# A change to a kernel

A Trainium2 kernel in Tile. Each change is traced through the code before it is run; then its result is given, and at the end why.

## The inputs

From the reference program:

~~~python
D_MODEL = 1024
BATCH = 1
SEQ = 512
DEPTH = 2
PLE_DIM = 256
HEAD_DIM = 64
SB_WIDTH = D_MODEL // 4
SB_HEADS = SB_WIDTH // HEAD_DIM
MLA_WIDTH = D_MODEL // 2
MLA_HEADS = MLA_WIDTH // HEAD_DIM
MLA_NOPE_DIM = 64
MLA_ROPE_DIM = 32
MLA_V_DIM = HEAD_DIM
MLA_Q_RANK = 384
MLA_KV_RANK = 256
CONV_WIDTH = D_MODEL // 4
CONV_K = 3
MIX_WIDTH = SB_WIDTH + MLA_WIDTH + CONV_WIDTH
IN_SIZES = (SB_WIDTH, SB_WIDTH, SB_WIDTH,
            MLA_Q_RANK, MLA_KV_RANK, MLA_ROPE_DIM,
            CONV_WIDTH, CONV_WIDTH, CONV_WIDTH)
IN_WIDTH = sum(IN_SIZES)
D_FF = 2816
Q_BLOCK = 128
ROPE_BASE = 10000.0
EPS = 1e-6
NEG_INF = -1e30
N_HEADS_A = 12
N_KV_A = 4
IDX_HEADS = 8
IDX_DIM = 64
IDX_ROPE_DIM = 32
TOPK_MAX = 256
DIL_PATTERNS = ((128, 1), (512, 4), (2048, 16))
HEADS_PER_DIL = 4
N_MEM_HEADS = 4
MEM_TOKENS = 256
D_FF_2 = ((8 * D_MODEL // 3 + 255) // 256) * 256
BLK = 128
ROPE_THETA = 10000.0
NEG = -1e30
A_IN = sum(A_SIZES)
B_IN = sum(B_SIZES)
def setup_inputs(seed=0):
    out = dict(first_inputs(seed))
    for name, value in second_inputs(seed + 1).items():
        if name != "x":
            out[name + "_2"] = value
    return out
def setup_inputs(seed=0):
    import zlib
    import numpy as np
    out = dict(_drawn_inputs(seed))
    spreads = {}
    factors = {'g_mla_q': 6.565,
     'g_mla_kv': 4.512,
     'g_ple_pre': 3.488,
     'l0_norm_mix_2': 7.922,
     'l0_norm_mem_2': 8.0,
     'l0_norm_ffn_2': 7.766,
     'l1_norm_mix_2': 8.0,
     'l1_norm_mem_2': 22.373,
     'l1_norm_ffn_2': 21.551}
    for name, (base, spread) in spreads.items():
        noise = np.random.default_rng([zlib.crc32(name.encode()), seed]).standard_normal(out[name].shape)
        drawn = base * np.exp(spread * noise) if base else spread * noise
        out[name] = __import__('jax').numpy.asarray(drawn.astype(out[name].dtype))
    for name, factor in factors.items():
        out[name] = (out[name] * factor).astype(out[name].dtype)
    return out
~~~

## The kernel

This version passes the check below. Parts that the changes do not touch are left out, as marked.

~~~python
from contextlib import ExitStack
import concourse.bass as bass
import concourse.tile as tile
from concourse import mybir
import concourse._compat as _compat
def _quiet(msg, *args, **kwargs):
    pass
_compat.warn_once_per_call_stack = _quiet
_compat.log.warn_once_per_call_stack = _quiet
try:
    bass.log.warn_once_per_call_stack = _quiet
except Exception:
# ... lines 13 to 23 left out
FULL = (0, 512)
HALF_A = (0, 256)
HALF_B = (256, 512)
GAINS1 = ["g_ffn1_pre", "g_ffn1_post", "g_mix_pre", "g_mix_post",
          "g_ffn2_pre", "g_ffn2_post", "g_ple_pre", "g_ple_post"]
GAINS2 = ["l0_norm_mix_2", "l0_norm_mem_2", "l0_norm_ffn_2",
          "l1_norm_mix_2", "l1_norm_mem_2", "l1_norm_ffn_2", "final_norm_2"]
def gain_columns():
    cols, n = {}, 0
    for i in range(2):
# ... lines 34 to 36 left out
        cols["g_mla_q", i] = n
        n += 3
        cols["g_mla_kv", i] = n
# ... lines 40 to 46 left out
class Net:
    def __init__(self, tc, t):
        self.tc, self.nc, self.t = tc, tc.nc, t
        nc = tc.nc
        self.T, self.S, self.V, self.G = nc.tensor, nc.scalar, nc.vector, nc.gpsimd
        self.n = 0
        self.stage = "s"
        self.gcol, _ = gain_columns()
    def nm(self, s):
        self.n += 1
        return f"{self.stage}_{s}_{self.n}"
    def tl(self, role, dt=F32):
        pool, tag, bufs = self.roles[role]
        return pool.tile([128, 512], dt, tag=tag, name=self.nm(tag), bufs=bufs)
    def two(self, role):
        return self.tl(role, F32R), self.tl(role, F32R)
    def ps(self, tag):
        return self.pp.tile([128, 512], F32, tag=tag, name=self.nm(tag))
    def small(self, w=4):
        return self.pc.tile([128, w], F32, tag=f"sm{w}", bufs=48, name=self.nm("sm"))
    def g(self, name, i, k):
        c = self.gcol[name, i] + k
        return self.gt[:, c:c + 1]
    def split(self, h, l, src, scale=None, eng=None):
        if scale is None:
            self.S.copy(h, src)
            (eng or self.V).tensor_tensor(l, src, h.bitcast(F32), op=ALU.subtract)
        else:
            self.S.activation(h, src, AF.Copy, scale=scale)
            self.V.scalar_tensor_tensor(l, src, scale, h.bitcast(F32), op0=ALU.mult, op1=ALU.subtract)
    def chunk(self, src, nb, width=128):
        n = nb * width
        raw = self.pw.tile([128, 1024], F32, tag="raw", bufs=self.n_raw, name=self.nm("raw"))
        self.nc.sync.dma_start(raw[:, :n].rearrange("p (b w) -> p b w", w=width), src)
        h = self.pw.tile([128, 1024], F32R, tag="wh", bufs=self.n_w, name=self.nm("wh"))
        l = self.pw.tile([128, 1024], F32R, tag="wl", bufs=self.n_w, name=self.nm("wl"))
        self.S.copy(h[:, :n], raw[:, :n])
        self.w_eng.tensor_tensor(l[:, :n], raw[:, :n], h[:, :n].bitcast(F32), op=ALU.subtract)
        return h, l
    def fm(self, name, m):
        a = self.t[name]
        return self.chunk(a[m], a.shape[2])
    def mm3(self, out, wh, wl, xh, xl, start, stop):
        T = self.T
        T.matmul(out, wh, xh, start=start, stop=False)
        T.matmul(out, wh, xl, start=False, stop=False)
        T.matmul(out, wl, xh, start=False, stop=stop)
    def gemm_tile(self, out, w, X, r=FULL, off=0):
        h, l = w
        n = len(X)
        c0, c1 = r
# ... lines 98 to 108 stand in the diff
                    self.mm3(p[:, :256], h[:, b], l[:, b], X[k][0][:, r[0]:r[1]], X[k][1][:, r[0]:r[1]],
                             k == 0, k == len(X) - 1)
# ... lines 111 to 117 stand in the diff
            if factor is None:
                self.V.tensor_tensor(out[rows, c0:c1], ap[rows, :], by[rows, c0:c1], op=ALU.mult)
            else:
                self.V.scalar_tensor_tensor(out[rows, c0:c1], ap[rows, :], factor, by[rows, c0:c1],
                                            op0=ALU.mult, op1=ALU.mult)
    def gemm_tok(self, out, ws, X, ts, width):
        n = len(X)
        per = 1024 // width
        T = self.T
        for k in range(n):
            h, l = ws[k // per]
            b = slice((k % per) * width, (k % per + 1) * width)
            xh, xl = X[k][0][:, ts], X[k][1][:, ts]
# ... lines 131 to 151 stand in the diff
        if post != 1.0:
            rp = self.small()
            self.V.tensor_scalar(rp[:, :nb], rc[:, :nb], post, None, op0=ALU.mult)
            rc = rp
        if R is not None:
            q = self.ps(tag)
            for b in range(nb):
                self.T.matmul(q[:, b * 128:(b + 1) * 128], rc[:, b:b + 1].to_broadcast([128, 128]),
                              self.ident, start=True, stop=True)
            self.S.copy(R[:, c0:c1], q[:, :c1 - c0])
        return rc
    def new_X(self, n=8):
        return [self.two("X") for _ in range(n)]
    def split_x(self, X, gname, i, r, k):
# ... lines 166 to 179 stand in the diff
        from concourse.masks import make_identity
        self.ident = pc.tile([128, 128], F32, name="ident")
        make_identity(nc, self.ident)
        self.identb = pc.tile([128, 128], BF, name="identb")
        V.tensor_copy(self.identb, self.ident)
        self.ones = pc.tile([128, 1], F32, name="ones")
        V.memset(self.ones, 1.0)
        self.mhalf = pc.tile([128, 4], F32, name="mhalf")
        V.memset(self.mhalf, -0.5)
        _, ng = gain_columns()
        self.gt = pc.tile([128, ng], F32, name="gains")
        nc.scalar.dma_start(self.gt, self.t["gains"])
# ... lines 192 to 196 left out
        G.affine_select(m2, m, pattern=[[-1, 128]], compare_op=ALU.is_ge, fill=-NEG, base=0, channel_multiplier=1)
# ... lines 198 to 200 left out
        G.affine_select(m3, m, pattern=[[-1, 128]], compare_op=ALU.is_gt, fill=NEG, base=0, channel_multiplier=1)
# ... lines 202 to 211 left out
        self.dupr = pc.tile([128, 128], F32, name="dupr")
        V.memset(self.dupr, 0.0)
        for a in (64, 96):
            V.tensor_tensor(self.dupr[:, a:a + 32], self.ident[:, 64:96], self.ident[:, 96:128], op=ALU.add)
# ... lines 216 to 218 left out
    def table(self, pos, c, out, keep_rows=None):
        V = self.V
        col = lambda j: self.cst[:, c + j:c + j + 1]
        ang, n = self.tl("e"), self.tl("e")
        V.tensor_scalar(ang, pos, col(0), None, op0=ALU.mult)
        big = 12582912.0
        V.tensor_scalar(n, ang, 0.15915494309189535, col(1), op0=ALU.mult, op1=ALU.add)
        V.tensor_scalar(n, n, big, big, op0=ALU.add, op1=ALU.subtract)
        c1 = 6.28125
        c2 = 0.0019350051879882812
        c3 = 3.019916050195114e-07
        for cc in (c1, c2, c3):
            V.scalar_tensor_tensor(ang, n, -cc, ang, op0=ALU.mult, op1=ALU.add)
        V.tensor_scalar(ang, ang, col(2), 3.1415925, op0=ALU.add, op1=ALU.min)
        V.tensor_scalar(ang, ang, -3.1415925, None, op0=ALU.max)
        self.S.activation(ang, ang, AF.Sin)
        V.tensor_scalar(out, ang, col(3), None, op0=ALU.mult)
    def pos_rows(self, name):
        pi = self.tl("e", I32)
        src = self.t[name]
        self.nc.scalar.dma_start(pi, src.to_broadcast([128, 512]))
        pf = self.tl("e")
        self.V.tensor_copy(pf, pi)
        return pf
    def ffn_up(self, X, wname, R_fn, hid):
        V, S, G = self.V, self.S, self.G
        nf = 22
        R = None
        def finish(f, pg, pu, r):
            c0, c1 = r
            w = c1 - c0
            t = self.tl("m")
            V.tensor_tensor(t[:, c0:c1], pg[:, :w], R[:, c0:c1], op=ALU.mult)
            S.activation(t[:, c0:c1], t[:, c0:c1], AF.Silu)
            G.tensor_tensor(t[:, c0:c1], t[:, c0:c1], R[:, c0:c1], op=ALU.mult)
            a = self.tl("m")
            V.tensor_tensor(a[:, c0:c1], pu[:, :w], t[:, c0:c1], op=ALU.mult)
            self.split(hid[f][0][:, c0:c1], hid[f][1][:, c0:c1], a[:, c0:c1])
        first = 1
        done = self.gemm_start(wname, 0, 2 * first, X)
        R = R_fn()
        for r, pss in done:
            for f in range(first):
                finish(f, pss[2 * f], pss[2 * f + 1], r)
        for f in range(first, nf):
            pss = []
            for c in (2 * f, 2 * f + 1):
                w = self.fm(wname, c)
                p = self.ps("mm")
                self.gemm_tile(p, w, X)
                pss.append(p)
            finish(f, pss[0], pss[1], FULL)
    def ffn_down(self, hid, wname, consume, halves):
        a = self.t[wname]
        cuts = ((0, 8), (8, 15), (15, 22))
        for m in range(8):
            ws = [self.chunk(a[m, :, k0:k1], k1 - k0) for k0, k1 in cuts]
            for r in ((HALF_A, HALF_B) if halves and m == 7 else (FULL,)):
                p = self.ps("mm")
                c0, c1 = r
                for (k0, k1), (h, l) in zip(cuts, ws):
                    for k in range(k0, k1):
                        b = slice((k - k0) * 128, (k - k0 + 1) * 128)
                        self.mm3(p[:, :c1 - c0], h[:, b], l[:, b], hid[k][0][:, c0:c1], hid[k][1][:, c0:c1],
                                 k == 0, k == 21)
                consume(m, p, r)
    def out_tiles(self, w_fn, Y, order, consume, halves):
        todo = [(m, FULL) for m in range(8)]
        if halves:
            todo[6:] = [(m, r) for r in (HALF_A, HALF_B) for m in (6, 7)]
        ws = {}
        for m, r in todo:
            if m not in ws:
                ws[m] = w_fn(m)
            h, l = ws[m]
            p = self.ps("mm")
            c0, c1 = r
            for j, k in enumerate(order):
                b = slice(k * 128, (k + 1) * 128)
                self.mm3(p[:, :c1 - c0], h[:, b], l[:, b], Y[k][0][:, c0:c1], Y[k][1][:, c0:c1],
# ... lines 299 to 319 stand in the diff
                self.G.tensor_tensor(self.x[k][:, c0:c1], self.x[k][:, c0:c1], t[:, c0:c1], op=ALU.add)
                self.split_x(X, gname, i, r, k)
        return X
    def plain_consumer(self, X, gname, i):
        def consume(m, p, r):
            c0, c1 = r
            self.V.tensor_tensor(self.x[m][:, c0:c1], p[:, :c1 - c0], self.x[m][:, c0:c1], op=ALU.add)
            if X is not None:
                self.split_x(X, gname, i, r, m)
        return consume
    def pair(self, role):
        t = self.tl(role, F32R)
        return t[:, 0:256], t[:, 256:512]
    def softmax_rows(self, parts):
        V, S = self.V, self.S
        n = len(parts)
        mn, den, rin = self.small(), self.small(), self.small()
        pss = []
        for j, (w, emit) in enumerate(parts):
            p = self.ps("at")
            emit(p)
            V.tensor_reduce(mn[:, j:j + 1], p[:, :w], axis=AX.X, op=ALU.min)
            pss.append(p)
# ... lines 343 to 347 left out
        for j, (w, _) in enumerate(parts):
            P = self.tl("m")
            S.activation(P[:, :w], pss[j][:, :w], AF.Exp, bias=low, scale=-1.0, accum_out=den[:, j:j + 1])
            out.append(P)
        d = den[:, 0:1]
        if n > 1:
            d = den[:, 2:3]
            V.tensor_tensor(d, den[:, 0:1], den[:, 1:2], op=ALU.add)
        V.reciprocal(rin[:, 0:1], d)
        for j, (w, _) in enumerate(parts):
            S.activation(out[j][:, :w], out[j][:, :w], AF.Copy, scale=rin[:, 0:1])
        return out
    def transpose_split(self, P, nblk, dh, dl):
        p = self.ps("tr")
# ... lines 362 to 364 left out
        self.S.copy(dh, v)
        self.V.tensor_tensor(dl, v, dh.bitcast(F32), op=ALU.subtract)
    def new_pt(self, n):
        return tuple(self.pa.tile([128, n, 256], F32R, tag=f"pt{x}{n}", name=self.nm("pt" + x), bufs=self.n_pt)
                     for x in "hl")
    def y_evac(self, Y, row0, out, src0, order=None):
        h, l = Y[0][row0:row0 + 64, :], Y[1][row0:row0 + 64, :]
        src = out[src0:src0 + 64, :]
        if order is not None:
            h = h.rearrange("p (j r) -> p r j", r=order)
            l = l.rearrange("p (j r) -> p r j", r=order)
            src = src.rearrange("p (r j) -> p r j", r=order)
        self.S.copy(h, src)
        self.V.tensor_tensor(l, src, h.bitcast(F32), op=ALU.subtract)
    def causal_out(self, weights, V, vcol, Y, yrow):
        out = self.ps("out")
# ... lines 381 to 392 left out
    def causal_head(self, q, k, rows, V, vcol, Y, yrow, masks=None):
        r0, r1 = rows
        def weights(i):
            n = (i + 1) * 128
            qs = slice(i * 128, (i + 1) * 128)
            def emit(p):
                T = self.T
                T.matmul(p[:, :n], q[0][r0:r1, qs], k[0][r0:r1, :n], start=True, stop=False)
                T.matmul(p[:, :n], q[0][r0:r1, qs], k[1][r0:r1, :n], start=False, stop=False)
                if masks is None:
                    T.matmul(p[:, i * 128:n], self.identb, self.maskq, start=False, stop=False)
                else:
                    T.matmul(p[:, :n], self.identb, masks[i], start=False, stop=False)
                T.matmul(p[:, :n], q[1][r0:r1, qs], k[0][r0:r1, :n], start=False, stop=True)
# ... lines 407 to 428 stand in the diff
            self.gemm_tile(p[:, :256], self.fm(name + "_k", m), X, (0, 256))
            t = self.tl("m")
            self.V.tensor_tensor(t[:, 0:256], p[:, :256], R[:, 0:256], op=ALU.mult)
            h, l = self.pair("mem")
            self.split(h, l, t[:, 0:256])
            K.append((h, l))
        return K, self.tok_values("mem", name + "_v", X, [rc[:, 0:1], rc[:, 1:2]], 2)
    def mem_head(self, q, K, V, h, Y):
        r0 = (h % 2) * 64
        r1 = r0 + 64
        k = K[h // 2]
        out = self.ps("out")
# ... lines 441 to 455 left out
    def tok_values(self, role, name, X, cols, n_tok, first=0, step=1):
        a = self.t[name]
        ws = [self.chunk(a[first + c], 4, 256) for c in range(2)]
        res = []
        for tok in range(n_tok):
            ts = slice(tok * 128, (tok + 1) * 128) if step == 1 else slice(tok, 512, step)
            p = self.ps("mm")
            self.gemm_tok(p[:, :256], ws, X, ts, 256)
            h, l = self.pair(role)
            self.split(h, l, p[:, :256], cols[tok])
            res.append((h, l))
        return res
    def mix1(self, i, X):
        V, S, G, T = self.V, self.S, self.G, self.T
        w = f"w_in{i}"
        started = self.start_pieces(w, 0, 2, X)
        R, rcol = self.pre_stats("at")
        def proj(m):
            if m < 2:
                return started[m]
            p = self.ps("mm")
            self.gemm_tile(p, self.fm(w, m), X)
            return p
        Y = [None] * 8
        qk = []
        for m in range(4):
            p = proj(m)
            t = self.tl("e")
            self.mul_from(t, p, R, 0.125 if m < 2 else None)
            h, l = self.two("q")
# ... lines 486 to 491 stand in the diff
            r0 = (h % 2) * 64
            r1 = r0 + 64
            qh, ql = qk[h // 2]
            kh, kl = qk[2 + h // 2]
            def weights(i):
                n = (i + 1) * 128
                qs = slice(i * 128, (i + 1) * 128)
                z = self.ps("at")
                T.matmul(z[:, :n], qh[r0:r1, qs], kh[r0:r1, :n], start=True, stop=False)
                T.matmul(z[:, :n], qh[r0:r1, qs], kl[r0:r1, :n], start=False, stop=False)
                T.matmul(z[:, i * 128:n], self.identb, self.maskt, start=False, stop=False)
                T.matmul(z[:, :n], ql[r0:r1, qs], kh[r0:r1, :n], start=False, stop=True)
                w, c = self.tl("m"), self.tl("m")
                S.activation(c[:, :n], z[:, :n], AF.Sigmoid, scale=-1.0)
                S.activation(w[:, :n], z[:, :n], AF.Sigmoid)
                rev = c[:, :n][:, ::-1]
                V.tensor_tensor_scan(rev, rev, self.ones.to_broadcast([128, n]), 1.0, op0=ALU.mult, op1=ALU.mult)
# ... lines 509 to 548 stand in the diff
            V.tensor_tensor(y, pc, R, op=ALU.mult)
            ph = proj(14 + j)
            u = self.tl("e")
            V.tensor_tensor(u, ph, R, op=ALU.mult)
            G.tensor_tensor(u, u, y, op=ALU.mult)
            wc = lambda tap: self.g("w_conv", i, tap * 2 + j)
            S.activation(y, u, AF.Copy, scale=wc(2))
            V.scalar_tensor_tensor(y[:, 1:], u[:, :511], wc(1), y[:, 1:], op0=ALU.mult, op1=ALU.add)
            V.scalar_tensor_tensor(y[:, 2:], u[:, :510], wc(0), y[:, 2:], op0=ALU.mult, op1=ALU.add)
            pb = proj(10 + j)
            V.tensor_tensor(u, pb, R, op=ALU.mult)
# ... lines 560 to 565 stand in the diff
            p = self.ps("mm")
            self.gemm_tok(p, [vw], ckv, slice(tok * 128, (tok + 1) * 128), 512)
            h, l = self.two("q")
            self.split(h, l, p)
            vm.append((h, l))
        kw = self.chunk(self.t[f"w_ukv_k{i}"], 8)
        pk, qw = [None], [None]
        def prepare(h):
            pair, o = divmod(h, 2)
            if o == 0:
                pk[0] = self.ps("mm")
                self.gemm_tile(pk[0], kw, ckv, FULL, pair * 2)
                qw[0] = self.chunk(self.t[f"w_uq{i}"][pair], 6)
            kh, kl = self.two("X")
# ... lines 580 to 587 stand in the diff
            V.tensor_tensor(t, pq, tab, op=ALU.mult)
            qh, ql = self.two("X")
            self.split(qh, ql, t, None, G)
            return (qh, ql), (kh, kl)
        heads = [prepare(h) for h in range(2)]
        for h in range(8):
            if h + 2 < 8:
                heads.append(prepare(h + 2))
            if h % 2 == 0:
                Y[2 + h // 2] = self.two("vs" if h < 4 else "X")
            self.causal_head(*heads[h], (0, 128), vm, h * 64, Y[2 + h // 2], h % 2 * 64)
        return Y
    def rope_tile(self, p, RC, RS, half, role, order=None, scale=None):
        V, T = self.V, self.T
# ... lines 602 to 604 left out
        q = self.ps("mm")
        T.matmul(q, self.perm[half], b, start=True, stop=True)
        V.tensor_tensor(a, q, a, op=ALU.add)
        h, l = self.two(role)
        if order is None:
            self.split(h, l, a, scale)
        else:
            self.split(h.rearrange("p (r j) -> p r j", r=order), l.rearrange("p (r j) -> p r j", r=order),
                       a.rearrange("p (j r) -> p r j", r=order), scale)
        return h, l
    def rope_tables(self, pos, c, R, ones=()):
        C, Sn = self.tl("tb"), self.tl("tb")
        self.table(pos, c, C)
        self.table(pos, c + 4, Sn)
        for a, b in ones:
            self.V.memset(C[a:b, :], 1.0)
        self.G.tensor_tensor(C, C, R, op=ALU.mult)
        self.G.tensor_tensor(Sn, Sn, R, op=ALU.mult)
        return C, Sn
    def mem_queries(self, p, R):
        t = self.tl("e")
        self.mul_from(t, p, R, -0.125)
        h, l = self.two("q")
        self.split(h, l, t, None, self.G)
        return h, l
    def mix2a(self, X, mem):
        V, S, G, T = self.V, self.S, self.G, self.T
        started = self.start_pieces("l0_w_in", 0, 2, X)
        R, rcol = self.pre_stats("at")
        IC, IS = self.rope_tables(self.pos_rows("positions_2"), 4, R, ones=((32, 64), (96, 128)))
        def proj(m):
            if m < 2:
                return started[m]
            p = self.ps("mm")
            self.gemm_tile(p, self.fm("l0_w_in", m), X)
            return p
        p = proj(0)
        a, b = self.tl("e"), self.tl("e")
        self.mul_from(a, p, IC, rows=slice(0, 64))
        self.mul_from(a, p, R, rows=slice(64, 128))
        self.mul_from(b, p, IS)
        q2 = self.ps("mm")
        T.matmul(q2, self.perm[16], b, start=True, stop=True)
        b2 = self.tl("e")
        V.tensor_tensor(b2[0:64, :], q2[0:64, :], a[0:64, :], op=ALU.add)
        q3 = self.ps("mm")
        T.matmul(q3, self.dupk[0:64, :], b2[0:64, :], start=True, stop=True)
        ki = self.two("k")
        self.split(ki[0], ki[1], q3)
        wi = self.pa.tile([128, 4, 8], F32, tag="wi", name=self.nm("wi"), bufs=1)
        pw = self.ps("mm")
# ... lines 656 to 660 left out
        qi = [self.rope_tile(proj(1 + m), IC, IS, 16, "q") for m in range(4)]
        sel = self.pa.tile([128, 1280], BF, tag="selm", name=self.nm("selm"), bufs=1)
        masks = [sel[:, c:c + n] for c, n in ((0, 128), (128, 256), (384, 384), (768, 512))]
        V.tensor_copy(masks[0], self.maskq)
        for i in (3, 2, 1):
# ... lines 666 to 668 left out
            for h in range(8):
                r0 = (h % 2) * 64
                r1 = r0 + 64
                p = self.ps("at")
# ... lines 673 to 675 left out
                S.activation(t[:, :n], p[:, :n], AF.Relu)
# ... lines 677 to 679 left out
                else:
                    V.scalar_tensor_tensor(sc[:, :n], t[:, :n], wcol, sc[:, :n], op0=ALU.mult, op1=ALU.add)
            G.affine_select(sc[:, i * 128:n], sc[:, i * 128:n], pattern=[[-1, 128]], compare_op=ALU.is_ge, fill=NEG,
                            base=0, channel_multiplier=1)
            for _ in range(16):
# ... lines 685 to 689 left out
        for m in range(2):
            Y[6 + m] = self.two("y")
            qm = self.mem_queries(proj(13 + m), R)
            for s in range(2):
                self.mem_head(qm, mem[0], mem[1], 2 * m + s, Y[6 + m])
        RC, RS = self.rope_tables(self.pos_rows("positions_2"), 12, R)
        vs = self.tok_values("v", "l0_w_inv", X, rcol, 4)
        ks, qt = [None, None], []
        for m in range(6):
            if m % 3 == 0:
                ks[m // 3] = self.rope_tile(proj(5 + m // 3), RC, RS, 32, "k")
            qt.append(self.rope_tile(proj(7 + m), RC, RS, 32, "q", None, -0.125))
        for m in range(6):
            Y[m] = self.two("X")
# ... lines 704 to 707 left out
    def mix2b(self, X, mem):
        V, S, G, T = self.V, self.S, self.G, self.T
        started = self.start_pieces("l1_w_in", 12, 2, X)
        R, rcol = self.pre_stats("at")
        rcls = self.class_columns()
        bands = []
        for r in range(4):
            f, f2 = self.tl("e"), self.tl("e")
            V.memset(f, 0.0)
            G.affine_select(f2, f, pattern=[[-1, 512]], compare_op=ALU.is_ge, fill=-NEG, base=r,
                            channel_multiplier=4)
            G.affine_select(f, f2, pattern=[[1, 512]], compare_op=ALU.is_ge, fill=-NEG, base=128 - r,
                            channel_multiplier=-4)
            b = self.pa.tile([128, 512], BF, tag="selm", name=self.nm("band"), bufs=4)
            V.tensor_copy(b, f)
            bands.append(b)
        f = self.tl("e")
        self.nc.scalar.dma_start(f[:, 0:128], self.t["mask16"])
        m16 = self.pa.tile([128, 128], BF, tag="m16", name=self.nm("m16"), bufs=1)
        V.tensor_copy(m16, f[:, 0:128])
        def proj(m):
            if m >= 12:
                return started[m - 12]
            p = self.ps("mm")
            self.gemm_tile(p, self.fm("l1_w_in", m), X)
            return p
        Y = [None] * 4
        for m in range(2):
            Y[2 + m] = self.two("y")
            qm = self.mem_queries(proj(12 + m), R)
            for s in range(2):
                self.mem_head(qm, mem[0], mem[1], 2 * m + s, Y[2 + m])
        RC, RS = self.rope_tables(self.pos_rows("positions_2"), 12, R)
        vs = [self.tok_values("v", "l1_w_inv", X, rcol if g == 0 else rcls, 4, 2 * g, 1 if g == 0 else 4)
              for g in range(3)]
        for m in range(2):
            Y[m] = self.two("y")
            k3, qg = [], []
            for g in range(3):
                k3.append(self.rope_tile(proj(4 * g + 2 + m), RC, RS, 32, "k", None if g == 0 else 4))
                qg.append(self.rope_tile(proj(4 * g + m), RC, RS, 32, "q", 4, -0.125))
            for s in range(2):
                r0, r1 = s * 64, s * 64 + 64
                out = self.ps("out")
# ... lines 752 to 775 left out
                    for j in range(4):
                        v = vs[0][j]
                        self.mm3(o, v[0][:, c], v[1][:, c], pth[:, j, :], ptl[:, j, :], j == 0, False)
                    for g in (1, 2):
                        for r in (2 * hf, 2 * hf + 1):
                            d = slice((r % 2) * 128, (r % 2 + 1) * 128)
                            v = vs[g][r]
                            self.mm3(o[:, d], v[0][:, c], v[1][:, c], pth[:, 3 + g, d], ptl[:, 3 + g, d],
                                     False, g == 2 and r == 2 * hf + 1)
                self.y_evac(Y[m], r0, out, r0, 4)
        return Y
# ... lines 787 to 793 stand in the diff
        return [rc[:, r:r + 1] for r in range(4)]
    def psum(self, stack, mm, other, tag):
        pool = stack.enter_context(self.tc.tile_pool(name=self.nm("psum"), bufs=1, space=PS, reuse_waits="tile"))
        return PsumPool(pool, {"mm": mm, tag: other})
    def ffn_phase(self, X, wname, i, post, nxt):
        self.stage = f"{wname}_{i}"
        self.w_eng = self.V
        with ExitStack() as st:
            self.pp = self.psum(st, 6, 2, "st")
            ph = st.enter_context(self.tc.tile_pool(name=self.nm("hid"), bufs=1, reuse_waits="tile"))
            hid = [(ph.tile([128, 512], F32R, name=self.nm("hh")), ph.tile([128, 512], F32R, name=self.nm("hl")))
# ... lines 805 to 813 stand in the diff
    def attn_pools(self, st, banks, roles, n_pt, mem_blocks=2):
        self.pp = PsumPool(st.enter_context(self.tc.tile_pool(name=self.nm("psum"), bufs=1, space=PS,
                                                              reuse_waits="tile")), banks)
        self.pa = st.enter_context(self.tc.tile_pool(name=self.nm("att"), bufs=1, reuse_waits="tile"))
        self.n_pt, self.mem_blocks = n_pt, mem_blocks
        self.w_eng = self.G
        self.roles = dict(self.base_roles)
        for role, n in roles.items():
            self.roles[role] = self.roles[n] if isinstance(n, str) else (self.pa, role, n)
    def run(self):
        tc, nc = self.tc, self.nc
        S, V, G = self.S, self.V, self.G
        with ExitStack() as top:
            self.pc = top.enter_context(tc.tile_pool(name="const", bufs=1))
            self.pw = top.enter_context(tc.tile_pool(name="w", bufs=1))
            self.px = top.enter_context(tc.tile_pool(name="x", bufs=1))
            self.n_raw, self.n_w = 2, 3
            self.base_roles = {"X": (self.px, "X", 16), "m": (self.px, "m", 10)}
            self.roles = self.base_roles
            self.x = [self.px.tile([128, 512], F32, name=f"x{k}") for k in range(8)]
            with tc.tile_pool(name="setup", bufs=1, reuse_waits="tile") as tmp:
                self.setup(tmp)
            for k in range(8):
                nc.sync.dma_start(self.x[k], self.t["x"][k])
            X = self.new_X()
            for r in (HALF_A, HALF_B):
                for k in range(8):
                    self.split_x(X, "g_ffn1_pre", 0, r, k)
            for i in range(2):
                X = self.ffn_phase(X, f"ffn1{i}", i, "g_ffn1_post", "g_mix_pre")
                self.stage = f"mix{i}"
# ... lines 845 to 853 stand in the diff
                self.stage = f"l{l}mix"
                with ExitStack() as st:
                    if l == 0:
                        self.attn_pools(st, BANKS, dict(e=5, k=4, tb=2, v=4, mem=4, q=12, memx="q", sc=2, y=4), 2)
                    else:
                        self.attn_pools(st, BANKS, dict(v=12, memx="v", k=6, mem="k", q=6, e=4, y=8, tb="m"), 2, 6)
                    mem = self.mem_kv(f"l{l}_mem", f"l{l}_norm_mem_2")
                    Y = (self.mix2a if l == 0 else self.mix2b)(X, mem)
                    X2 = self.new_X()
                    order = (6, 7, 0, 1, 2, 3, 4, 5) if l == 0 else (2, 3, 0, 1)
                    self.out_tiles(lambda m: self.fm(f"l{l}_w_out", m), Y, order,
                                   self.plain_consumer(X2, f"l{l}_norm_ffn_2", 0), False)
                    X = X2
                X = self.ffn_phase(X, f"l{l}", 0, None, "l1_norm_mix_2" if l == 0 else None)
            with ExitStack() as st:
                self.pp = self.psum(st, 6, 2, "st")
                R, _ = self.pre_stats("st", [FULL])
                for k in range(8):
                    V.scalar_tensor_tensor(self.x[k], self.x[k], self.g("final_norm_2", 0, k), R,
                                           op0=ALU.mult, op1=ALU.mult)
                    nc.sync.dma_start(self.t["out"][k * 128:(k + 1) * 128, :], self.x[k])
    def ple_phase(self, X, i, nxt):
        nc, V, S, G = self.nc, self.V, self.S, self.G
        self.stage = f"ple{i}"
        self.w_eng = self.V
        with ExitStack() as st:
            self.pp = self.psum(st, 6, 2, "st")
            pa = st.enter_context(self.tc.tile_pool(name=self.nm("ple"), bufs=1, reuse_waits="tile"))
            P = []
            for k in range(2):
                raw = pa.tile([128, 512], F32, name=self.nm("p"))
                nc.sync.dma_start(raw, self.t["p"][i, k])
                h, l = pa.tile([128, 512], F32R, name=self.nm("ph")), pa.tile([128, 512], F32R, name=self.nm("pl"))
                self.split(h, l, raw)
                P.append((h, l))
            pr = []
            for c in range(2):
                w = self.chunk(self.t[f"ple_proj{i}"][c], 8)
                for m in range(4):
                    p = self.ps("mm")
                    self.gemm_tile(p, w, P, FULL, m * 2)
                    t = pa.tile([128, 512], F32, name=self.nm("pr"))
# ... lines 896 to 902 stand in the diff
                V.tensor_tensor(t[:, c0:c1], p[:, :c1 - c0], R[:, c0:c1], op=ALU.mult)
                S.activation(t[:, c0:c1], t[:, c0:c1], AF.Sigmoid)
                if len(yg) <= m:
# ... lines 906 to 912 stand in the diff
            for r, pss in done:
                for m in range(2):
                    finish(m, pss[m], r)
            for m in range(2, 8):
                w = self.fm(f"ple_gate{i}", m)
                for r in ((HALF_A, HALF_B) if m == 7 else (FULL,)):
# ... lines 919 to 925 stand in the diff
        self.pool, self.bufs = pool, bufs
    def tile(self, shape, dt, tag, name):
        return self.pool.tile(shape, dt, tag=tag, name=name, bufs=self.bufs[tag])
def _fm(w):
    import numpy as np
    k, m = w.shape
    if m % 128:
        w = np.concatenate([w, np.zeros((k, 128 - m % 128), w.dtype)], axis=1)
    return w.reshape(k // 128, 128, -1, 128).transpose(2, 1, 0, 3)
def _tok(w):
    return w.reshape(2, 4, 128, 256).transpose(0, 2, 1, 3)
def _group(a, n):
# ... lines 938 to 942 left out
def _layout(t):
# ... lines 944 to 948 left out
    d["positions"] = t["positions"]
# ... lines 950 to 995 left out
    for (name, i), c in cols.items():
# ... lines 997 to 1025 left out
def kernel(**inputs):
# ... lines 1027 to 1029 left out
    t = {k: np.asarray(v) for k, v in inputs.items()}
    arrays = {f"in_{k}_dram": np.ascontiguousarray(v) for k, v in _layout(t).items()}
    nc = bacc.Bacc("TRN2", target_bir_lowering=False, num_devices=1)
    aps = {}
    for k, a in arrays.items():
# ... lines 1035 to 1040 left out
~~~

## The check

Each version is built for the chip and then run in the instruction-level simulator with its race detector on. The run must end, and the outputs must be finite and agree with the reference within bounds. A version can fail by a data race, a semaphore race, a deadlock, NaN or inf, wrong values, a read of memory that it has not written, or a refusal by the build. The simulator fills memory that was never written with NaN and refuses most reads of bytes that still belong to an earlier tile. Tile gives a tile its slot at its first write; tiles of one tag take their slots in the order in which the code first writes them, while other ready work may be reordered; a deadlock over slots is found when the kernel is built. The race detector takes semaphore waits and drains, with what follows from them, as order. Queue order serves between TensorE's matmuls and transposes, except in the row-tile case below; on another engine it does not order a compute instruction's write after an earlier compute instruction's read, whatever the distance. It also counts as data races, when nothing orders them, two engines on one PSUM bank and 32-partition quadrant, reads included; two matmuls from different row tiles of one tiling mode into one bank and quadrant; and two Pool instructions in which different Q7 cores both read or both write the same 16 partitions, the cores being counted from each operand's start partition. A wait on an engine's compute instruction covers its earlier compute instructions. Most reads of SBUF or PSUM bytes last written under another tensor's name are refused, padding included.

## Change 1, to the kernel above

~~~diff
--- before.py
+++ after.py
@@ -98,11 +98,11 @@
         for k in range(n):
             b = slice((off + k) * 128, (off + k + 1) * 128)
             self.mm3(out, h[:, b], l[:, b], X[k][0][:, c0:c1], X[k][1][:, c0:c1], k == 0, k == n - 1)
-    def gemm_start(self, name, m0, n, X):
+    def gemm_start(self, name, m0, n, X, tags=("mm", "mm")):
         ws = [self.fm(name, m0 + c) for c in range(n)]
         done = []
-        for r in (HALF_A, HALF_B):
-            pss = [self.ps("mm") for _ in ws]
+        for r, tag in zip((HALF_A, HALF_B), tags):
+            pss = [self.ps(tag) for _ in ws]
             for k in range(len(X)):
                 b = slice(k * 128, (k + 1) * 128)
                 for p, (h, l) in zip(pss, ws):
@@ -111,7 +111,7 @@
             done.append((r, pss))
         return done
     def start_pieces(self, name, m0, n, X):
-        done = self.gemm_start(name, m0, n, X)
+        done = self.gemm_start(name, m0, n, X, ("mm", "tr"))
         return [[(r[0], r[1], pss[c][:, :256]) for r, pss in done] for c in range(n)]
     def mul_from(self, out, p, by, factor=None, rows=slice(0, 128)):
         for c0, c1, ap in (p if isinstance(p, list) else [(0, 512, p)]):
@@ -131,21 +131,23 @@
             T.matmul(out, xh, h[:, b], start=k == 0, stop=False)
             T.matmul(out, xh, l[:, b], start=False, stop=False)
             T.matmul(out, xl, h[:, b], start=False, stop=k == n - 1)
-    def square_into(self, acc, src, first, r=FULL, eng=None):
+    def square_into(self, accs, j, src, r=FULL, fast=False):
         c0, c1 = r
-        if first:
-            self.S.activation(acc[:, c0:c1], src, AF.Square)
+        acc = accs[j % 2][:, c0:c1]
+        if j < 2:
+            self.S.activation(acc, src, AF.Square)
         else:
-            sq = self.tl("m")
-            self.S.activation(sq[:, c0:c1], src, AF.Square)
-            (eng or self.G).tensor_tensor(acc[:, c0:c1], acc[:, c0:c1], sq[:, c0:c1], op=ALU.add)
-    def rstd(self, acc, R, r, dim, tag, post=1.0):
+            sq = self.tl("m")[:, c0:c1]
+            self.S.activation(sq, src, AF.Square)
+            (self.V if fast or j % 2 else self.G).tensor_tensor(acc, acc, sq, op=ALU.add)
+    def rstd(self, accs, R, r, dim, tag, post=1.0):
         c0, c1 = r
         nb = (c1 - c0) // 128
         p = self.ps(tag)
         for b in range(nb):
-            self.T.matmul(p[:, b:b + 1], acc[:, c0 + b * 128:c0 + (b + 1) * 128], self.ones[:, 0:1],
-                          start=True, stop=True)
+            for j, acc in enumerate(accs):
+                self.T.matmul(p[:, b:b + 1], acc[:, c0 + b * 128:c0 + (b + 1) * 128], self.ones[:, 0:1],
+                              start=j == 0, stop=j == len(accs) - 1)
         v, rc = self.small(), self.small()
         self.V.tensor_scalar(v[:, :nb], p[:, :nb], 1.0 / dim, EPS, op0=ALU.mult, op1=ALU.add)
         self.G.tensor_tensor(rc[:, :nb], v[:, :nb], self.mhalf[:, :nb], op=ALU.pow)
@@ -166,14 +168,14 @@
         c0, c1 = r
         self.split(X[k][0][:, c0:c1], X[k][1][:, c0:c1], self.x[k][:, c0:c1], self.g(gname, i, k))
     def pre_stats(self, tag, ranges=(HALF_A, HALF_B)):
-        acc, R = self.tl("m"), self.tl("m")
+        accs, R = [self.tl("m"), self.tl("m")], self.tl("m")
         cols = []
         for r in ranges:
             for k in range(8):
-                self.square_into(acc, self.x[k][:, r[0]:r[1]], k == 0, r)
-            rc = self.rstd(acc, R, r, 1024, tag)
+                self.square_into(accs, k, self.x[k][:, r[0]:r[1]], r)
+            rc = self.rstd(accs, R, r, 1024, tag)
             cols += [rc[:, b:b + 1] for b in range((r[1] - r[0]) // 128)]
-        self.acc = acc
+        self.accs = accs
         return R, cols
     def setup(self, tmp):
         nc, V, G, pc = self.nc, self.V, self.G, self.pc
@@ -299,21 +301,21 @@
                          j == 0, j == len(order) - 1)
             consume(m, p, r)
     def post_consumer(self, gname, i, role):
-        yg, acc = [], self.tl("m")
+        yg, accs = [], [self.tl("m"), self.tl("m")]
         def consume(m, p, r):
             c0, c1 = r
             w = c1 - c0
             if len(yg) <= m:
                 yg.append(self.tl(role))
             self.S.activation(yg[m][:, c0:c1], p[:, :w], AF.Copy, scale=self.g(gname, i, m))
-            self.square_into(acc, p[:, :w], m == 0, r, self.V if m == 7 else None)
-        return yg, acc, consume
-    def post_update(self, yg, acc, post, gname, i, tag):
+            self.square_into(accs, m, p[:, :w], r, m >= 6)
+        return yg, accs, consume
+    def post_update(self, yg, accs, post, gname, i, tag):
         X = self.new_X()
         R = self.tl("m")
         for r in (HALF_A, HALF_B):
             c0, c1 = r
-            self.rstd(acc, R, r, 1024, tag, post)
+            self.rstd(accs, R, r, 1024, tag, post)
             for k in range(8):
                 t = self.tl("m")
                 self.V.tensor_tensor(t[:, c0:c1], yg[k][:, c0:c1], R[:, c0:c1], op=ALU.mult)
@@ -407,22 +409,23 @@
             return self.softmax_rows([(n, emit)])[0]
         self.causal_out(weights, V, vcol, Y, yrow)
     def mem_kv(self, name, gname):
-        acc = self.tl("m")
+        accs = [self.tl("m"), self.tl("m")]
         X = []
         for k in range(8):
             m = self.tl("m")
             m, sq = m[:, 0:256], m[:, 256:512]
             self.nc.sync.dma_start(m, self.t["mem_2"][k])
-            if k == 0:
-                self.S.activation(acc[:, 0:256], m, AF.Square)
+            acc = accs[k % 2][:, 0:256]
+            if k < 2:
+                self.S.activation(acc, m, AF.Square)
             else:
                 self.S.activation(sq, m, AF.Square)
-                self.G.tensor_tensor(acc[:, 0:256], acc[:, 0:256], sq, op=ALU.add)
+                (self.V if k % 2 else self.G).tensor_tensor(acc, acc, sq, op=ALU.add)
             h, l = self.pair("memx")
             self.split(h, l, m, self.g(gname, 0, k))
             X.append((h, l))
         R = self.tl("m")
-        rc = self.rstd(acc, R, (0, 256), 1024, "at")
+        rc = self.rstd(accs, R, (0, 256), 1024, "at")
         K = []
         for m in range(2):
             p = self.ps("mm")
@@ -486,6 +489,40 @@
             self.split(h, l, t, None, G)
             qk.append((h, l))
         vs = self.tok_values("vs", f"w_inv{i}", X, rcol, 4)
+        pos = self.pos_rows("positions")
+        tab = self.tl("c")
+        self.table(pos, 0, tab)
+        V.memset(tab[0:64, :], 1.0)
+        def latent(m0, n, gname):
+            cs, accs = [], [self.tl("m"), self.tl("m")]
+            for j in range(n):
+                p = proj(m0 + j)
+                c = self.tl("e")
+                V.tensor_tensor(c, p, R, op=ALU.mult)
+                self.square_into(accs, j, c)
+                cs.append(c)
+            Rc = self.tl("m")
+            self.rstd(accs, Rc, FULL, 128 * n, "at")
+            out = []
+            for j in range(n):
+                G.tensor_tensor(cs[j], cs[j], Rc, op=ALU.mult)
+                h, l = self.two("c")
+                self.split(h, l, cs[j], self.g(gname, i, j))
+                out.append((h, l))
+            return out
+        cq = latent(4, 3, "g_mla_q")
+        ckv = latent(7, 2, "g_mla_kv")
+        p = proj(9)
+        t = self.tl("e")
+        V.tensor_tensor(t, p, R, op=ALU.mult)
+        V.tensor_tensor(t, t, tab, op=ALU.mult)
+        p2 = self.ps("mm")
+        T.matmul(p2, self.dupr, t, start=True, stop=True)
+        kr = self.tl("c", F32R)
+        krh, krl = kr[64:128, :], kr[0:64, :]
+        S.copy(krh, p2[64:128, :])
+        V.tensor_tensor(krl, p2[64:128, :], krh.bitcast(F32), op=ALU.subtract)
+        V.tensor_scalar(tab, tab, -(96.0 ** -0.5), None, op0=ALU.mult)
         for h in range(4):
             if h % 2 == 0:
                 Y[h // 2] = self.two("y")
@@ -509,40 +546,6 @@
                 V.tensor_tensor(w[:, :n - 1], w[:, :n - 1], c[:, 1:n], op=ALU.mult)
                 return w
             self.causal_out(weights, vs, h * 64, Y[h // 2], r0)
-        pos = self.pos_rows("positions")
-        tab = self.tl("c")
-        self.table(pos, 0, tab)
-        V.memset(tab[0:64, :], 1.0)
-        def latent(m0, n, gname):
-            cs, acc = [], self.tl("m")
-            for j in range(n):
-                p = proj(m0 + j)
-                c = self.tl("e")
-                V.tensor_tensor(c, p, R, op=ALU.mult)
-                self.square_into(acc, c, j == 0)
-                cs.append(c)
-            Rc = self.tl("m")
-            self.rstd(acc, Rc, FULL, 128 * n, "at")
-            out = []
-            for j in range(n):
-                G.tensor_tensor(cs[j], cs[j], Rc, op=ALU.mult)
-                h, l = self.two("c")
-                self.split(h, l, cs[j], self.g(gname, i, j))
-                out.append((h, l))
-            return out
-        cq = latent(4, 3, "g_mla_q")
-        ckv = latent(7, 2, "g_mla_kv")
-        p = proj(9)
-        t = self.tl("e")
-        V.tensor_tensor(t, p, R, op=ALU.mult)
-        V.tensor_tensor(t, t, tab, op=ALU.mult)
-        p2 = self.ps("mm")
-        T.matmul(p2, self.dupr, t, start=True, stop=True)
-        kr = self.tl("c", F32R)
-        krh, krl = kr[64:128, :], kr[0:64, :]
-        S.copy(krh, p2[64:128, :])
-        V.tensor_tensor(krl, p2[64:128, :], krh.bitcast(F32), op=ALU.subtract)
-        V.tensor_scalar(tab, tab, -(96.0 ** -0.5), None, op0=ALU.mult)
         for j in range(2):
             pc = proj(12 + j)
             y = self.tl("e")
@@ -560,6 +563,7 @@
             G.tensor_tensor(y, y, u, op=ALU.mult)
             Y[6 + j] = self.two("y")
             self.split(Y[6 + j][0], Y[6 + j][1], y)
+        self.w_eng = V
         vw = self.chunk(self.t[f"w_ukv_v{i}"], 2, 512)
         vm = []
         for tok in range(4):
@@ -580,8 +584,8 @@
             src = pk[0][o * 64:o * 64 + 64, :]
             S.copy(kh[0:64, :], src)
             V.tensor_tensor(kl[0:64, :], src, kh[0:64, :].bitcast(F32), op=ALU.subtract)
-            G.tensor_copy(kh[64:128, :], krh.bitcast(F32))
-            G.tensor_copy(kl[64:128, :], krl.bitcast(F32))
+            V.tensor_copy(kh[64:128, :], krh.bitcast(F32))
+            V.tensor_copy(kl[64:128, :], krl.bitcast(F32))
             pq = self.ps("mm")
             self.gemm_tile(pq, qw[0], cq, FULL, o * 3)
             t = self.tl("e")
@@ -787,7 +791,8 @@
     def class_columns(self):
         p = self.ps("at")
         for r in range(4):
-            self.T.matmul(p[:, r:r + 1], self.acc[:, r:512:4], self.ones[:, 0:1], start=True, stop=True)
+            for j in range(2):
+                self.T.matmul(p[:, r:r + 1], self.accs[j][:, r:512:4], self.ones[:, 0:1], start=j == 0, stop=j == 1)
         v, rc = self.small(), self.small()
         self.V.tensor_scalar(v, p[:, :4], 1.0 / 1024, EPS, op0=ALU.mult, op1=ALU.add)
         self.G.tensor_tensor(rc, v, self.mhalf, op=ALU.pow)
@@ -805,9 +810,9 @@
                    for _ in range(22)]
             self.ffn_up(X, f"{wname}_gu", lambda: self.pre_stats("st")[0], hid)
             if post is not None:
-                yg, acc, consume = self.post_consumer(post, i, "m")
+                yg, accs, consume = self.post_consumer(post, i, "m")
                 self.ffn_down(hid, f"{wname}_dn", consume, True)
-                return self.post_update(yg, acc, 0.5, nxt, i, "st")
+                return self.post_update(yg, accs, 0.5, nxt, i, "st")
             X2 = self.new_X() if nxt is not None else None
             self.ffn_down(hid, f"{wname}_dn", self.plain_consumer(X2, nxt, 0), False)
             return X2
@@ -845,9 +850,10 @@
                 with ExitStack() as st:
                     self.attn_pools(st, BANKS, dict(e=5, y=8, q=8, vs=4, c=12), 2)
                     Y = self.mix1(i, X)
-                    yg, acc, consume = self.post_consumer("g_mix_post", i, "q")
+                    self.w_eng = self.G
+                    yg, accs, consume = self.post_consumer("g_mix_post", i, "q")
                     self.out_tiles(lambda m: self.fm(f"w_out{i}", m), Y, (6, 7, 0, 1, 2, 3, 4, 5), consume, True)
-                    X = self.post_update(yg, acc, 1.0, "g_ffn2_pre", i, "at")
+                    X = self.post_update(yg, accs, 1.0, "g_ffn2_pre", i, "at")
                 X = self.ffn_phase(X, f"ffn2{i}", i, "g_ffn2_post", "g_ple_pre")
                 X = self.ple_phase(X, i, ("g_ffn1_pre", 1) if i == 0 else ("l0_norm_mix_2", 0))
             for l in range(2):
@@ -896,7 +902,7 @@
                     S.copy(t, p)
                     pr.append(t)
             R = None
-            yg, acc = [], self.tl("m")
+            yg, accs = [], [self.tl("m"), self.tl("m")]
             def finish(m, p, r):
                 c0, c1 = r
                 t = self.tl("m")
@@ -906,7 +912,7 @@
                     yg.append(pa.tile([128, 512], F32, name=self.nm("yg")))
                 e = pr[m]
                 G.tensor_tensor(e[:, c0:c1], t[:, c0:c1], e[:, c0:c1], op=ALU.mult)
-                self.square_into(acc, e[:, c0:c1], m == 0, r, V if m == 7 else None)
+                self.square_into(accs, m, e[:, c0:c1], r, m >= 6)
                 S.activation(yg[m][:, c0:c1], e[:, c0:c1], AF.Copy, scale=self.g("g_ple_post", i, m))
             done = self.gemm_start(f"ple_gate{i}", 0, 2, X)
             R = self.pre_stats("st")[0]
@@ -919,7 +925,7 @@
                     p = self.ps("mm")
                     self.gemm_tile(p[:, :r[1] - r[0]], w, X, r)
                     finish(m, p, r)
-            return self.post_update(yg, acc, 1.0, nxt[0], nxt[1], "st")
+            return self.post_update(yg, accs, 1.0, nxt[0], nxt[1], "st")
 BANKS = {"mm": 3, "at": 2, "tr": 2, "out": 1}
 class PsumPool:
     def __init__(self, pool, bufs):
~~~

### Trace

1. The hunks in order.
- `gemm_start`: takes `tags`, the PSUM tag of each half.
- `start_pieces`: second half now in tag `tr`.
- `square_into`: two accumulators by `j % 2`; a square tile of tag `m` from j = 2 on; the add is on VectorE for odd j or `fast`, otherwise on Pool.
- `rstd`: two matmuls per column, start on the first.
- `pre_stats`: two accumulators, `self.accs`.
- `post_consumer`, `post_update`: two accumulators of tag `m`.
- `mem_kv`: two accumulators, 256 columns.
- `mix1`: position table, latents and rotary key move before the four scan heads; `self.w_eng = V` before the value weights; two Pool copies become VectorE copies.
- `class_columns`: two matmuls per column.
- `ffn_phase`, `run`, `ple_phase`: renames, the `w_eng` reset, a list of two accumulators.

2. `gemm_start` and `start_pieces`. With n = 2, half A takes two `mm` banks of 3 and half B takes two `tr` banks of 2. Does `tr` exist in each caller's pool? `start_pieces` is called by `mix1`, `mix2a` and `mix2b`, all under `BANKS`, which has `"tr": 2`. `ffn_up` and `ple_phase` call `gemm_start` with the default `("mm", "mm")` against six `mm` banks: two pieces times two halves is 4. The first later user of `tr` is `transpose_split`, after `started` can be consumed; in `mix1` `proj(0)` and `proj(1)` read them first. This closes.

3. `square_into` values. For j = 0 and 1 an activation writes `accs[0]` and `accs[1]`, so no add reads unwritten bytes. j = 2 adds into `accs[0]`, j = 7 into `accs[1]`. Every caller runs j over at least 2 (`latent(7, 2, ...)` gives j = 0, 1), so both halves of the sum exist before `rstd`. Pool operands are SBUF tiles: `acc` and `sq`, never PSUM, since the PSUM source `p[:, :w]` goes only to ScalarE. Legal.

4. `rstd` accumulation. Column b: matmul of `accs[0]` with start, then `accs[1]` without. The Trainium skill's PSUM page says a start matmul clears the bits of the whole 2 KiB bank on the written quadrants, not the data. Column b = 1's start comes after column 0 has had its second matmul, so nothing open is cut; TensorE matmuls complete in program order. `class_columns` has the same order. The sums are right.

5. Slots of tag `m`, 10 buffers in `self.px`. In `pre_stats` live tiles are two accumulators, R and a square: 4. `mem_kv` adds a rolling input tile, which is released after its split. In `latent` the live set is the outer R, two accumulators, a square and later Rc. All are under 10.

6. `mix1` move. Tag `c`, 12 buffers: `tab` 1, `cq` 6, `ckv` 4, `kr` 1, total 12. Tag `e`, 5 buffers: the position tiles and `ang`, `n` pass through; `latent` holds three `c` tiles, which die at their splits. Names used by the moved block, `R`, `proj`, `rcol`, exist above it; `krh`, `tab`, `cq` and `ckv` are made before `prepare` reads them. The VectorE copies move 64 partitions between starts 0 or 64 and 64, one input each, legal. `w_eng` on VectorE subtracts two SBUF tiles starting at partition 0. This closes.

7. `post_consumer` in the mix phase uses role `q`, 8 buffers, for `yg`, so tag `m` holds only accumulators, a square, R and t. `ple_phase` keeps `yg` in `pa`. The FFN phase is different: `self.post_consumer(post, i, "m")` puts all eight `yg` tiles in tag `m`. Does the extra accumulator still fit?

8. FFN trips, first call `ffn10`. The tiles of `ffn_up` are released by then: R, the statistics accumulators and the `t`, `a` tiles have had their last readers.
- m = 0: `yg[0]`, `accs[0]` written: 2 live.
- m = 1: `yg[1]`, `accs[1]`: 4 live.
- m = 2: `yg[2]`, square: 6 at the peak, 5 after the add.
- m = 6: `yg[6]` makes 7 + 2 = 9, the square is the 10th; its add releases it.
- m = 7, HALF_A: `yg[7]` makes 8 + 2 = 10. Then `sq = self.tl("m")[:, c0:c1]` needs an 11th.

9. Can one of the ten be released first? Each `yg[k]` is last read in `post_update` by `self.V.tensor_tensor(t[:, c0:c1], yg[k][:, c0:c1], R[:, c0:c1], ...)`, and R comes from `rstd`. HALF_A of `rstd` needs `accs[1]` complete over columns 0 to 255, which needs the very square waiting for a slot. `accs[1]` is therefore held too. R and t are themselves later tiles of tag `m`.

10. Could `accs[0]` go early, because its last add is at m = 6 and its matmuls are ready? Its last readers are the HALF_B matmuls into a new tile `p = self.ps(tag)` of `st`, 2 banks. The order of first writes in `st` is p of A, q of A, p of B. q of A is written from `rc`, which needs both accumulators of half A. So p of B cannot be written before the square at m = 7, and `accs[0]` stays held. No reordering breaks this.

11. The count must agree with the earlier version, which passes. There, eight `yg` plus one `acc` plus one square is 10, exactly fitting. In `post_update`, eight `yg`, `acc` and R are 10, and t would be an 11th; but the HALF_B `rstd` needs no t, so it can run ahead, and `acc` is released to t. That escape does not exist for the square in step 8, since everything that would free a slot lies behind it.

12. Weighing. The PSUM tags, accumulation groups, engine legality and the moved block in `mix1` hold on the printed lines. The FFN phase with `post` set needs 11 live tiles in a 10-slot tag at m = 7, and the holders wait on the tile that cannot be placed. This is independent of schedule and occurs in the first FFN. The forecast is a deadlock over slots, found while the kernel is built.

Verdict before the run: it deadlocks (chance of passing: 3 in 100).

### Result

The version deadlocked.

~~~text
DeadlockException: Deadlock detected!
Tile ffn10_0_m_405_2612 (needed by I-2613, InstActivation from kernel.py::141) is waiting for a slot of tag 'm' of pool 'x' (bufs=10); all of that tag's slots are held by ffn10_0_m_310_1897, ffn10_0_m_311_1898, ffn10_0_m_322_1984, ffn10_0_m_333_2072, ffn10_0_m_344_2160, ffn10_0_m_356_2250, ffn10_0_m_368_2340, ffn10_0_m_380_2430, ffn10_0_m_392_2520, ffn10_0_m_404_2610.
Tile mix0_wh_501_3056 (needed by I-3058, InstTensorCopy from kernel.py::83) is waiting for a slot of tag 'wh' of pool 'w' (bufs=3); all of that tag's slots are held by mix0_wh_454_2823, mix0_wh_457_2829, mix0_wh_494_3019.
Tile mix0_raw_509_3096 (needed by I-3097, InstDMACopy from kernel.py::80) is waiting for a slot of tag 'raw' of pool 'w' (bufs=2); all of that tag's slots are held by mix0_raw_500_3054, mix0_raw_506_3090.
If the tiles on a line above must be live at the same time, raise bufs= for their tag or give some of them another tag.
  line 1043, in kernel: with tile.TileContext(nc, schedule_with_timeline_sim=True) as tc:
~~~

## Trying a fix

Step 8 found it. The ten holders are `accs` (310, 311) and eight `yg` tiles (322 to 404); `ffn10_0_m_405_2612` is the square at m = 7. A repair must take tiles out of `m`: `ph` can hold both accumulators without enlarging `m` in every phase.

~~~diff
--- before.py
+++ after.py
@@ -301,6 +301,6 @@
                          j == 0, j == len(order) - 1)
             consume(m, p, r)
-    def post_consumer(self, gname, i, role):
-        yg, accs = [], [self.tl("m"), self.tl("m")]
+    def post_consumer(self, gname, i, role, acc_role="m"):
+        yg, accs = [], [self.tl(acc_role), self.tl(acc_role)]
         def consume(m, p, r):
             c0, c1 = r
@@ -811,5 +811,6 @@
             self.ffn_up(X, f"{wname}_gu", lambda: self.pre_stats("st")[0], hid)
             if post is not None:
-                yg, accs, consume = self.post_consumer(post, i, "m")
+                self.roles = dict(self.base_roles, acc=(ph, "acc", 2))
+                yg, accs, consume = self.post_consumer(post, i, "m", "acc")
                 self.ffn_down(hid, f"{wname}_dn", consume, True)
                 return self.post_update(yg, accs, 0.5, nxt, i, "st")
~~~

At m = 7 tag `m` now holds eight `yg` and one square, 9 of 10; in `post_update` eight `yg`, R and t make 10. The accumulators add 4 KiB per partition to the 88 KiB of `hid`, below the roughly 100 KiB that the `l1mix` pools likely take. The mix lines of the message look like followers of the first. The remaining risk is a fault in the later phases, which the deadlock hid. Chance of passing: 85 in 100.

The patched version passed the check.

The pass confirms that moving both accumulators to `ph` ends the deadlock and that no second fault lay behind it for the check; the patched version was not run on a chip. The patch cures the fault for the check. It gives up 4 KiB per partition while `ph` is open and keeps both accumulators. Placing `yg` in a pool of the phase, as `ple_phase` does, was not tried. The comparison with the `l1mix` pools rests partly on left-out lines, as its "likely" admits.

## Why change 1 failed

The deciding rule is the check's own: a tile gets its slot at its first write, and a tag has only its `bufs` slots, so a tile on which every holder's last reader depends can never be placed. Before the change, the single accumulator of `post_consumer` left one slot of `m` for the square at m = 7 in the FFN phase; that spare slot was the whole protection.

On a chip. The build stops while the instructions are being ordered, so no program exists and nothing reaches a chip.

The trace in hindsight. The forecast was right. Step 8 decided it by its count, and steps 9 and 10, which hold, showed that no holder can leave first. Step 6 wrongly lists `rcol` among the names that the moved block uses; its printed lines never read it, which changes nothing in the outcome.

Step 2 closed for all three callers of `start_pieces` but tested only the order in `mix1`. In `mix2b`, `mem_head` comes between `proj(12)` and `proj(13)`, and its body is partly left out. The patched version keeps `("mm", "tr")` and passes, so that order brings no deadlock or wrong values in the check.

Step 11's account of how the earlier kernel escaped, with the HALF_B `rstd` running ahead of `t`, is inference, not run separately.

To carry over. When a change adds a long-lived tile to a shared tag, count the live tiles at their peak, here the last loop trip, for each caller and role, here the one that also puts `yg` in `m`. If they exceed the slots, check whether every holder's last reader depends on the tile still waiting.
